# A change to a kernel

A Trainium2 kernel in Tile. Each change is traced through the code before it is run; then its result is given, and at the end why.

## The inputs

From the reference program:

~~~python
D_MODEL = 1024
BATCH = 1
SEQ = 512
DEPTH = 2
N_MIXERS = 2
EPS = 1e-6
SSM_EXPAND = 2
SSM_D_INNER = SSM_EXPAND * D_MODEL
SSM_HEAD_DIM = 64
SSM_HEADS = SSM_D_INNER // SSM_HEAD_DIM
SSM_GROUPS = 8
SSM_HEADS_PER_GROUP = SSM_HEADS // SSM_GROUPS
SSM_STATE = 128
SSM_CONV = 4
SSM_CHUNK = 128
SSM_BC_DIM = SSM_GROUPS * SSM_STATE
SSM_CONV_DIM = SSM_D_INNER + 2 * SSM_BC_DIM
SSM_IN_DIM = SSM_D_INNER + SSM_CONV_DIM + SSM_HEADS
ATT_HEAD_DIM = 64
ATT_Q_HEADS = D_MODEL // ATT_HEAD_DIM
ATT_KV_HEADS = 4
ATT_GQA = ATT_Q_HEADS // ATT_KV_HEADS
ATT_WIDTH = ATT_Q_HEADS * ATT_HEAD_DIM
ATT_KV_WIDTH = ATT_KV_HEADS * ATT_HEAD_DIM
ATT_IN_DIM = 2 * ATT_WIDTH + 2 * ATT_KV_WIDTH
WINDOW = 128
ATT_BLOCK = 128
ROPE_THETA = 500000.0
ROPE_DIM = ATT_HEAD_DIM // 4
N_SSM_LAYERS = (DEPTH + 1) // 2
N_ATT_LAYERS = DEPTH // 2
CHUNK = 64
D_CONV = D_MODEL // 2
N_CONV_GROUPS = 4
CONV_WIDTH = 31
D_POOL = D_MODEL // 2
POOL_WINDOWS = (2, 4, 8, 16)
HG_HEADS = 8
HG_DV = HG_DK
def setup_inputs(seed=0):
    out = dict(first_inputs(seed))
    for name, value in second_inputs(seed + 1).items():
        if name != "x":
            out[name + "_2"] = value
    return out
def setup_inputs(seed=0):
    import zlib
    import numpy as np
    out = dict(_drawn_inputs(seed))
    spreads = {}
    factors = {'att_sinks': 6.453,
     'cp_dw_b_2': 8.0,
     'cp_ln_g_2': 3.464,
     'cp_ln_b_2': 8.0,
     'cp_pool_scale_2': 2.769,
     'hg_gn_g_2': 3.843}
    for name, (base, spread) in spreads.items():
        noise = np.random.default_rng([zlib.crc32(name.encode()), seed]).standard_normal(out[name].shape)
        drawn = base * np.exp(spread * noise) if base else spread * noise
        out[name] = __import__('jax').numpy.asarray(drawn.astype(out[name].dtype))
    for name, factor in factors.items():
        out[name] = (out[name] * factor).astype(out[name].dtype)
    return out
~~~

## The kernel

This version passes the check below. Parts that the changes do not touch are left out, as marked.

~~~python
from contextlib import ExitStack
import numpy as np
import concourse.bass as bass
import concourse.tile as tile
from concourse import mybir
from concourse.bass_utils import run_bass_kernel_spmd
F32 = mybir.dt.float32
F32R = mybir.dt.float32r
AF = mybir.ActivationFunctionType
ALU = mybir.AluOpType
AX = mybir.AxisListType
PSUM = bass.MemoryType.PSUM
P = 128
T = 512
NK = 8
NEG = -1.0e30
# ... lines 17 to 23 left out
    def tile(self, shape, dtype, tag, name):
        banks = self.share[tag]
        b = banks[self.turn[tag] % len(banks)]
        self.turn[tag] += 1
        return self.pool.tile(shape, dtype, tag=f"bank{b}", name=name)
# ... lines 29 to 34 left out
        self.cx = cx
# ... lines 36 to 49 left out
        self.cx.nc.sync.dma_start(out=t[:, :n], in_=ap)
# ... lines 51 to 77 left out
        got = self.parts.pop(self.at)
# ... lines 79 to 85 left out
def mmk(cx, out, w, nk, xs, k0=0, first=True, last=True, m=P, a=0, half=None):
# ... lines 87 to 92 left out
def outer(cx, outs, ws, xs, half=None):
# ... lines 94 to 97 left out
def split_scaled(cx, hi, lo, x, g):
    nc = cx.nc
    nc.scalar.activation(out=hi, in_=x, func=AF.Copy, scale=g)
# ... lines 101 to 115 left out
def xpair(cx, k):
    hi = cx.cp.tile([P, T], F32R, tag=f"xh{k}", name=f"xh{k}")
    lo = cx.cp.tile([P, T], F32R, tag=f"xl{k}", name=f"xl{k}")
    return hi, lo
class Norm:
    def __init__(self, cx, n, dim, add, apart=True, quick=False):
        self.cx, self.n, self.dim, self.eng, self.apart, self.quick = cx, n, dim, add, apart, quick
# ... lines 123 to 128 left out
        cx, nc = self.cx, self.cx.nc
# ... lines 130 to 143 left out
    def columns(self, x, at, c0, n):
        for c in range(c0, c0 + n):
            self.cx.nc.tensor.matmul(
                out=self.ps[:, at + c : at + c + 1], lhsT=x[:, c * P : (c + 1) * P],
                rhs=self.cx.ones[:, 0:1], start=True, stop=True,
            )
    def begin(self, half=None, tag="mm"):
        cx = self.cx
        c0, n = (0, 4) if half is None else (2 * half, 2)
        self.ps = cx.ps.tile([P, T], F32, tag=tag, name="ss")
# ... lines 154 to 159 left out
        cx, nc = self.cx, self.cx.nc
# ... lines 161 to 168 left out
    def spread(self, half=None, tag="mm"):
        cx = self.cx
        c0, n = (0, 4) if half is None else (2 * half, 2)
        ps2 = cx.ps.tile([P, T], F32, tag=tag, name="rsb")
        for c in range(n):
            cx.nc.tensor.matmul(
                out=ps2[:, c * P : (c + 1) * P], lhsT=self.r[:, c0 + c : c0 + c + 1].to_broadcast([P, P]),
                rhs=cx.ident, start=True, stop=True,
# ... lines 177 to 182 left out
class Normed:
    def __init__(self, cx, gain):
        self.cx, self.gain = cx, gain
        self.xs = [xpair(cx, k) for k in range(NK)]
        self.rs = cx.cp.tile([P, T], F32, tag="rs", name="rs")
        self.norm = Norm(cx, NK, 1024, cx.nc.vector, apart=False)
    def split(self, k, t=slice(0, T)):
        hi, lo = self.xs[k]
        split_scaled(self.cx, hi[:, t], lo[:, t], self.cx.X[k][:, t], self.gain(k))
    def split_all(self):
        for k in range(NK):
            self.split(k)
    def squares(self):
        for k in range(NK):
            self.norm.add(self.cx.X[k])
    def factors(self, tag="mm"):
        self.norm.begin(tag=tag)
        self.norm.sums()
        self.rcol = self.norm.r
    def spread(self, tag="mm"):
        self.cx.nc.scalar.copy(self.rs, self.norm.spread(tag=tag))
def mamba(cx):
    nc, sp = cx.nc, cx.sp
    with ExitStack() as es:
        lp, ps = cx.layer(es, "l0", mm=(0, 1, 2), tr=(3, 4), cb=(5,), seg=(6,), yd=(7,))
        nm = Normed(cx, lambda k: cx.v("pre_norm", k))
        xs, rs = nm.xs, nm.rs
        nm.split_all()
        H2 = 64
        (w,) = cx.w.next()
        ww = list(cx.w.next())
        pd = ps.tile([P, T], F32, tag="mm", name="pd")
        px = ps.tile([P, T], F32, tag="mm", name="pu")
        for k in range(NK):
            mmk(cx, pd[:H2], w, 1, xs, k, k == 0, k == NK - 1, m=H2, a=k)
            mmk(cx, px, ww[0], 1, xs, k, k == 0, k == NK - 1, a=k)
        ww = list(cx.w.next())
        nm.squares()
        nm.factors("tr")
        px1 = ps.tile([P, T], F32, tag="cb", name="pu")
        mmk(cx, px1, ww.pop(0), NK, xs)
        nm.spread("tr")
        def small(tag):
            where = {"sa": "z0", "sb": "z0", "sc": "z1", "sd": "z1", "dt": "hs", "acs": "hs"}[tag]
            return lp.tile([H2, T], F32, tag=where, name=tag, bufs=2)
        x_ = small("sa")
        nc.vector.tensor_tensor(out=x_, in0=pd[:H2], in1=rs[:H2], op=ALU.mult)
        nc.vector.tensor_scalar(
            out=x_, in0=x_, scalar1=cx.v("dt_bias", 0, H2), scalar2=None, op0=ALU.add
        )
        ab = small("sb")
        nc.vector.scalar_tensor_tensor(out=ab, in0=x_, scalar=-1.0, in1=x_, op0=ALU.mult, op1=ALU.min)
        e = small("sc")
        nc.scalar.activation(out=e, in_=ab, func=AF.Exp)
        den = small("sd")
        nc.vector.tensor_scalar(out=den, in0=e, scalar1=2.0, scalar2=None, op0=ALU.add)
        nc.vector.reciprocal(out=den, in_=den)
        nc.vector.tensor_tensor(out=e, in0=e, in1=den, op=ALU.mult)
        z2 = small("sb")
        nc.vector.tensor_tensor(out=z2, in0=e, in1=e, op=ALU.mult)
        pl = small("sd")
        nc.vector.tensor_scalar(out=pl, in0=z2, scalar1=1.0 / 15, scalar2=None, op0=ALU.mult)
        for c in (13, 11, 9, 7, 5, 3, 1):
            nc.vector.scalar_tensor_tensor(
                out=pl, in0=pl, scalar=1.0 / c, in1=z2 if c > 1 else e, op0=ALU.add, op1=ALU.mult
            )
        nc.vector.tensor_scalar(out=x_, in0=x_, scalar1=0.0, scalar2=None, op0=ALU.max)
        dt = small("dt")
        nc.vector.scalar_tensor_tensor(out=dt, in0=pl, scalar=2.0, in1=x_, op0=ALU.mult, op1=ALU.add)
        ea = sp.tile([H2, 1], F32, tag="ea", name="ea")
        nc.scalar.activation(out=ea, in_=cx.v("a_log", 0, H2), func=AF.Exp)
        a = small("sc")
        nc.vector.tensor_scalar(
            out=a, in0=dt, scalar1=ea[:, 0:1], scalar2=-1.0, op0=ALU.mult, op1=ALU.mult
        )
        acs = small("acs")
        for c in range(4):
            s = slice(c * P, (c + 1) * P)
            nc.vector.tensor_tensor_scan(
                out=acs[:, s], data0=cx.ones[:H2, :], data1=a[:, s], initial=0.0,
                op0=ALU.mult, op1=ALU.add,
            )
        R = lp.tile([72, T], F32R, tag="R", name="R")
        hi64 = lp.tile([H2, T], F32R, tag="z0", name="hi64", bufs=2)
        nc.scalar.copy(hi64, acs)
        nc.scalar.copy(R[0:32], acs[0:32])
        nc.vector.tensor_tensor(
# ... lines 270 to 275 stand in the diff
            out=N[32:64], in0=hi64[32:64].bitcast(F32), in1=acs[32:64], op=ALU.subtract
        )
        scr = cx.dp.tile([8, 32, P], F32, tag="scr", name="scr")
        for r in range(2):
            nc.sync.dma_start(
                out=scr[4 * r : 4 * r + 4].rearrange("c h s -> h c s"),
                in_=N[32 * r : 32 * r + 32].bitcast(F32).rearrange("h (c s) -> h c s", c=4),
            )
        dteT = small("sc")
        for c in range(3):
            s = slice(c * P, (c + 1) * P)
            nc.scalar.activation(
                out=dteT[:32, s], in_=acs[:32, s], func=AF.Exp, scale=-1.0,
                bias=acs[:32, c * P + P - 1 : c * P + P],
            )
        cdT = sp.tile([32, 2], F32, tag="cdT", name="cdT")
        cdd = sp.tile([32, 2, 32], F32, tag="cdd", name="cdd")
        for i in range(2):
            e0 = (i + 1) * P + P - 1
            nc.scalar.activation(out=cdT[:, i : i + 1], in_=acs[:32, e0 : e0 + 1], func=AF.Exp)
            nc.vector.tensor_scalar(
                out=cdd[:, i, :], in0=cx.ident[:32, :32], scalar1=cdT[:, i : i + 1], scalar2=None, op0=ALU.mult
            )
        tok = lp.tile([P, 288], F32, tag="tok", name="tok")
        dtk = tok[:, 0:128].rearrange("p (c h) -> p c h", c=4)
        dek = tok[:, 128:224].rearrange("p (c h) -> p c h", c=3)
        cdk = tok[:, 224:288].rearrange("p (c h) -> p c h", c=2)
        def token_rows():
            pt = ps.tile([P, T], F32, tag="tr", name="pt")
            for c in range(4):
                nc.tensor.transpose(pt[:, 32 * c : 32 * c + 32], dt[:32, c * P : (c + 1) * P], cx.ident[:32, :32])
            for c in range(3):
                nc.tensor.transpose(
                    pt[:, P + 32 * c : P + 32 * c + 32], dteT[:32, c * P : (c + 1) * P], cx.ident[:32, :32]
                )
            nc.tensor.matmul(out=pt[:, 224:288], lhsT=cx.ones[:32, :], rhs=cdd, start=True, stop=True)
            nc.scalar.copy(tok, pt[:, :288])
        cw = lp.tile([P, 160], F32, tag="cw", name="cw")
        at = cx.at["conv_w"]
        nc.vector.tensor_scalar(out=cw, in0=cx.vt[:, at : at + 160], scalar1=0.5, scalar2=None, op0=ALU.mult)
        Y = [None] * 16
        ny = Norm(cx, 16, 2048, nc.gpsimd)
        G = [dict() for _ in range(8)]
        def conv(g, which, w, vt):
            if w is None:
                pu = (px, px1)[vt]
            else:
                pu = ps.tile([P, T], F32, tag="mm", name="pu")
                mmk(cx, pu, w, NK, xs)
            u = lp.tile([P, T], F32, tag="u", name="u", bufs=2)
            nc.vector.tensor_tensor(out=u, in0=pu, in1=rs, op=ALU.mult)
            o = lp.tile([P, T], F32, tag=which, name=which, bufs=2)
            nc.scalar.activation(
                out=o, in_=u, func=AF.Identity, scale=cw[:, 4 * vt + 3 : 4 * vt + 4], bias=cw[:, 128 + vt : 129 + vt]
            )
            for j in (2, 1, 0):
                d = 3 - j
                nc.vector.scalar_tensor_tensor(
                    out=o[:, d:], in0=u[:, : T - d], scalar=cw[:, 4 * vt + j : 4 * vt + j + 1], in1=o[:, d:],
                    op0=ALU.mult, op1=ALU.add,
                )
            silu(cx, nc.vector, o, u)
            G[g][which] = o
        def gate(g, i, w):
            pu = ps.tile([P, T], F32, tag="mm", name="pu")
            mmk(cx, pu, w, NK, xs)
            o = lp.tile([P, T], F32, tag=f"z{i}", name=f"z{i}", bufs=2)
            nc.vector.scalar_tensor_tensor(out=o, in0=pu, scalar=0.5, in1=rs, op0=ALU.mult, op1=ALU.mult)
            u = lp.tile([P, T], F32, tag="u", name="th", bufs=2)
            silu(cx, nc.vector, o, u)
            G[g][f"z{i}"] = o
        def inputs(g, i, w):
            if i < 2:
                conv(g, f"x{i}", w, 2 * g + i)
            elif i == 2:
                conv(g, "B", w, 16 + g)
            elif i == 3:
                conv(g, "C", w, 24 + g)
            else:
                gate(g, i - 4, w)
        def tokens(g, i):
            d = G[g]
            p_ = ps.tile([P, T], F32, tag="tr", name="tr")
            for c in range(4):
                s = slice(c * P, (c + 1) * P)
                nc.tensor.transpose(p_[:, s], d[f"x{i}"][:, s], cx.ident)
            h0 = 4 * g + 2 * i
            if i == 0:
                d["xdt"] = lp.tile([P, 4, 4, 64], F32, tag="xdt", name="xdt", bufs=2)
                d["xde"] = lp.tile([P, 3, 4, 64], F32, tag="xde", name="xde", bufs=1)
            h = slice(2 * i, 2 * i + 2)
            nc.vector.tensor_tensor(
                out=d["xdt"][:, :, h, :],
                in0=p_.rearrange("p (c h q) -> p c h q", c=4, h=2),
                in1=dtk[:, :, h0 : h0 + 2, None].to_broadcast([P, 4, 2, 64]),
                op=ALU.mult,
            )
            nc.gpsimd.tensor_tensor(
                out=d["xde"][:, :, h, :],
                in0=d["xdt"][:, 0:3, h, :],
                in1=dek[:, :, h0 : h0 + 2, None].to_broadcast([P, 3, 2, 64]),
                op=ALU.mult,
            )
        def scores(g):
            d = G[g]
            p_ = ps.tile([P, T], F32, tag="cb", name="cb")
# ... lines 382 to 391 stand in the diff
            for c in range(3):
                s = slice(c * P, (c + 1) * P)
                nc.tensor.transpose(p_[:, s], d["B"][:, s], cx.ident)
            d["bt"] = lp.tile([P, 384], F32, tag="bt", name="bt", bufs=1)
            nc.scalar.copy(d["bt"], p_[:, :384])
        def states(g):
            d = G[g]
            hs = lp.tile([P, 3, 256], F32, tag="hs", name="hs", bufs=2)
            d["hs"] = hs
            for c in range(3):
                p_ = ps.tile([P, T], F32, tag="tr", name="st")
                nc.tensor.matmul(
                    out=p_[:, :256], lhsT=d["bt"][:, c * P : (c + 1) * P], rhs=d["xde"][:, c],
                    start=True, stop=True,
                )
                if c == 0:
                    nc.scalar.copy(hs[:, 0], p_[:, :256])
                else:
                    nc.gpsimd.tensor_tensor(
                        out=hs[:, c].rearrange("p (h q) -> p h q", h=4),
                        in0=hs[:, c - 1].rearrange("p (h q) -> p h q", h=4),
                        in1=cdk[:, c - 1, 4 * g : 4 * g + 4, None].to_broadcast([P, 4, 64]),
                        op=ALU.mult,
                    )
                    nc.vector.tensor_tensor(out=hs[:, c], in0=hs[:, c], in1=p_[:, :256], op=ALU.add)
# ... lines 417 to 447 stand in the diff
            po = ps.tile([P, T], F32, tag="tr", name="yo")
            for c in range(3):
                s = slice(c * P, (c + 1) * P)
                nc.tensor.matmul(
                    out=po[:, s], lhsT=d["hs"][:, c, 64 * h0 : 64 * h0 + 128],
                    rhs=d["C"][:, (c + 1) * P : (c + 2) * P], start=True, stop=True,
                )
            nc.vector.tensor_tensor(out=eb, in0=eb, in1=po[:, :384], op=ALU.mult)
            y = lp.tile([P, T], F32, tag="y", name=f"y{t}", bufs=17)
            nc.vector.scalar_tensor_tensor(
                out=y, in0=d[f"x{i}"], scalar=cx.v("ssm_d", t), in1=d["yd"], op0=ALU.mult, op1=ALU.add
            )
            nc.gpsimd.tensor_tensor(out=y[:, P:], in0=y[:, P:], in1=eb, op=ALU.add)
            nc.vector.tensor_tensor(out=y, in0=y, in1=d[f"z{i}"], op=ALU.mult)
            ny.add(y)
            Y[t] = y
        ys = []
        def gained(n):
            for t in range(len(ys), n):
                tag = ("xh" if t < 8 else "xl") + str(t % 8)
                hi = cx.cp.tile([P, T], F32R, tag=tag, name=f"yh{t}")
                lo = lp.tile([P, T], F32R, tag="y", name=f"yl{t}", bufs=17)
                split_scaled(cx, hi, lo, Y[t], cx.v("gate_norm", t))
                ys.append((hi, lo))
        out = []
        def early(i):
            if i % 2 == 0:
                w = cx.w.next()
                p_ = ps.tile([P, T], F32, tag="mm", name="po")
                out.append((p_, w))
                mmk(cx, p_, w[0], 8, ys, 0, True, False)
            else:
                p_, w = out[-1]
                mmk(cx, p_, w[1], 6, ys, 8, False, False)
        for g in range(9):
            for i in range(6):
                if g == 0 and i < 2:
                    inputs(0, i, None)
                elif g < 8:
                    if not ww:
                        ww = list(cx.w.next())
                    inputs(g, i, ww.pop(0))
                elif i < 4:
                    if i == 0:
                        gained(14)
                    early(i)
                if g > 0:
                    q = g - 1
                    if i == 0:
                        if q == 0:
                            token_rows()
                        scores(q)
                        tokens(q, 0)
                    elif i == 1:
                        tokens(q, 1)
                        btok(q)
                        decays(q, 0)
# ... lines 505 to 520 stand in the diff
            mmk(cx, p_, w[1], 2, ys, 14, False, True, a=6)
        rsy = lp.tile([P, T], F32, tag="z0", name="rsy", bufs=2)
        nc.scalar.copy(rsy, ny.finish(tag="tr"))
        held = {}
        def product(m, half=None):
            if m < 2:
                return out[m][0]
            if m not in held:
                held[m] = cx.w.next()
            n = T if half is None else T // 2
            p_ = ps.tile([P, n], F32, tag="mm", name="po")
            for i, w in enumerate(held[m]):
                mmk(cx, p_, w, 8, ys, 8 * i, i == 0, i == 1, half=half)
            return p_
        return post_norm(cx, lp, 0, product, rsy, ["x0", "x0", "x1", "x1", "B", "B", "C", "C"], {}, ("cb", "tr"))
def post_norm(cx, lp, layer, product, rsy, tags, bufs, psum, whole=6):
    nc = cx.nc
    norm = Norm(cx, NK, 1024, nc.vector, quick=True)
    out = [
        lp.tile([P, T], F32, tag=tags[m], name=f"o{m}", bufs=bufs.get(tags[m], 2)) for m in range(NK)
    ]
    def take(m, half=None):
        p_ = product(m, half)
        t = slice(0, T) if half is None else slice(256 * half, 256 * half + 256)
        if rsy is not None:
            nc.vector.tensor_tensor(out=out[m][:, t], in0=p_, in1=rsy[:, t], op=ALU.mult)
        else:
            nc.vector.tensor_copy(out[m][:, t], p_)
        norm.add(out[m][:, t] if rsy is not None or m == NK - 1 else p_, t, m == NK - 1)
    for m in range(whole):
        take(m)
    name, col = (("pre_norm", 8), ("norm_mix", 0))[layer]
    nm = Normed(cx, lambda k: cx.v(name, col + k))
    def update(half, r):
        t = slice(256 * half, 256 * half + 256)
        for m in range(NK):
            o, x = out[m][:, t], cx.X[m][:, t]
            nc.vector.scalar_tensor_tensor(
                out=o, in0=o, scalar=cx.v("post_norm", 8 * layer + m), in1=r[:, :256], op0=ALU.mult, op1=ALU.mult
            )
            nc.vector.tensor_tensor(out=x, in0=x, in1=o, op=ALU.add)
            if m % 2:
                hi, lo = (y[:, t] for y in nm.xs[m])
                nc.scalar.activation(out=hi, in_=x, func=AF.Copy, scale=nm.gain(m))
                nc.scalar.activation(out=o, in_=x, func=AF.Copy, scale=nm.gain(m))
                nc.gpsimd.tensor_tensor(out=lo, in0=o, in1=hi.bitcast(F32), op=ALU.subtract)
            else:
                nm.split(m, t)
    rr = []
    for half in range(2):
        for m in range(whole, NK):
            take(m, half)
        norm.begin(half, tag=psum[0])
        norm.sums(half)
        rr.append(norm.spread(half, tag=psum[1]))
    for half in range(2):
        update(half, rr[half])
    return nm
def rope_tables(cx, lp, pi):
    nc = cx.nc
    TWO_PI_INV = 0.15915494309189535
    MAGIC = 12582912.0
    C1, C2, C3 = 6.28125, 1.93500518798828125e-3, 3.01992452e-7
    cosT = lp.tile([P, T], F32, tag="cosT", name="cosT")
    sinT = lp.tile([P, T], F32, tag="sinT", name="sinT")
    ang = lp.tile([P, T], F32, tag="qr", name="ang", bufs=2)
    nc.vector.tensor_copy(ang, pi)
    nc.vector.tensor_scalar(out=ang, in0=ang, scalar1=cx.v("inv", 0), scalar2=None, op0=ALU.mult)
    k = cosT
    nc.vector.tensor_scalar(out=k, in0=ang, scalar1=TWO_PI_INV, scalar2=MAGIC, op0=ALU.mult, op1=ALU.add)
    nc.vector.tensor_scalar(out=k, in0=k, scalar1=MAGIC, scalar2=None, op0=ALU.subtract)
    for c in (C1, C2, C3):
        nc.vector.scalar_tensor_tensor(out=ang, in0=k, scalar=-c, in1=ang, op0=ALU.mult, op1=ALU.add)
    nc.vector.tensor_scalar(
        out=ang, in0=ang, scalar1=3.1415925, scalar2=-3.1415925, op0=ALU.min, op1=ALU.max
    )
    nc.scalar.activation(out=sinT, in_=ang, func=AF.Sin)
    nc.vector.tensor_scalar(out=sinT, in0=sinT, scalar1=cx.v("sgn", 0), scalar2=None, op0=ALU.mult)
    nc.scalar.activation(out=cosT, in_=ang, func=AF.Sin, scale=0.5)
    nc.vector.tensor_tensor(out=cosT, in0=cosT, in1=cosT, op=ALU.mult)
    nc.vector.tensor_scalar(out=cosT, in0=cosT, scalar1=-2.0, scalar2=1.0, op0=ALU.mult, op1=ALU.add)
    return cosT, sinT
def attention(cx, nm):
    nc, sp = cx.nc, cx.sp
    with ExitStack() as es:
        lp, ps = cx.layer(es, "l1", mm=(6, 7, 1), po=(2,), tr=(3, 4), sc=(0, 5))
        cx.amask = lp.tile([P, 2, 256], F32, tag="amask", name="amask")
        pi = lp.tile([P, T], mybir.dt.int32, tag="qr", name="pi", bufs=2)
        nc.gpsimd.dma_start(out=pi, in_=cx.I["positions"].to_broadcast([P, T]))
        nc.gpsimd.dma_start(out=cx.amask, in_=cx.I["amask"])
# ... lines 611 to 613 left out
        first.append(ps.tile([P, T], F32, tag="po", name="pq"))
# ... lines 615 to 622 left out
        def value(half):
            pv = ps.tile([P, T], F32, tag="sc", name="pv")
            for b in range(2):
# ... lines 626 to 634 left out
                nc.scalar.activation(
                    out=V[:, c], in_=pv[:, 256 * b : 256 * b + 256], func=AF.Copy, scale=rcol[:, c : c + 1]
# ... lines 637 to 654 left out
        for j in range(2):
            kr = rope(first[j])
            for r in (0, 64):
# ... lines 658 to 660 left out
                nc.vector.tensor_scalar(
                    out=kh[:, :P], in0=cx.ident, scalar1=0.0, scalar2=None, op0=ALU.mult
# ... lines 663 to 696 left out
        def score(t, n):
# ... lines 698 to 703 left out
            for i in range(2):
# ... lines 705 to 709 left out
                nc.vector.tensor_tensor_reduce(
                    out=pt[:, i], in0=p_[:, i], in1=cx.amask[:, 0 if n == 0 else 1], scale=0.125,
# ... lines 712 to 715 left out
        def softmax(t):
# ... lines 717 to 720 left out
            for n in range(4):
                for i in range(2):
                    c = 2 * n + i
                    nc.scalar.activation(
                        out=d["p"][n][:, i], in_=d["p"][n][:, i], func=AF.Exp, bias=nm[:, c : c + 1],
# ... lines 726 to 729 left out
            nc.vector.tensor_tensor(
                out=es_.rearrange("p (n i) -> p n i", i=2), in0=nm.rearrange("p (n i) -> p n i", i=2),
                in1=sk[:, None, :].to_broadcast([P, 4, 2]), op=ALU.add,
            )
            nc.scalar.activation(out=es_, in_=es_, func=AF.Exp)
# ... lines 735 to 737 left out
        def values(t):
            d = D[t]
            po = ps.tile([P, T], F32, tag="po", name="po")
            for n in range(4):
# ... lines 742 to 750 left out
                for i in range(2):
                    for b in range(b0, 2):
                        nc.tensor.transpose(tr[:, b, i], pt[:, i, b * P : (b + 1) * P], cx.ident)
# ... lines 754 to 794 left out
def residual(cx, m, p_, t=slice(0, T)):
    x = cx.X[m][:, t]
    cx.nc.vector.tensor_tensor(out=x, in0=p_, in1=x, op=ALU.add)
def ffn(cx, layer, banks, out=None):
    nc = cx.nc
    with ExitStack() as es:
        lp, ps = cx.layer(es, f"ffn{layer}", mm=banks)
# ... lines 802 to 846 left out
def conv_pool(cx, nm):
    nc, sp = cx.nc, cx.sp
    with ExitStack() as es:
        lp, ps = cx.layer(es, "l2", mm=(2, 0, 5, 7, 1), conv=(3, 4), ln=(6,))
# ... lines 851 to 873 left out
        def conv(i):
# ... lines 875 to 877 left out
            for j in range(TAPS_POOL):
                tap = cx.v("dw_w", 31 * i + j)
                t = g if j == 0 else lp.tile([P, T], F32, tag="ct", name="ct", bufs=8)
                if j < TAPS_ACT:
                    nc.scalar.activation(out=t, in_=av[:, j : j + T], func=AF.Copy, scale=tap)
                else:
                    nc.gpsimd.tensor_tensor(out=t, in0=av[:, j : j + T], in1=tap.to_broadcast([P, T]), op=ALU.mult)
# ... lines 885 to 899 left out
        def conv_pe(i):
            d = D[i]
            pc = ps.tile([P, T], F32, tag="conv", name="pc")
            for j in range(31 - TAPS_PE, 31):
# ... lines 904 to 906 left out
                nc.scalar.activation(out=dh, in_=cx.ident, func=AF.Copy, scale=th[:, c])
                nc.scalar.activation(out=dl, in_=cx.ident, func=AF.Copy, scale=tl[:, c])
# ... lines 909 to 991 left out
        for i in range(4):
            nc.tensor.matmul(out=pm, lhsT=cx.ones, rhs=A[i], start=i == 0, stop=i == 3)
# ... lines 994 to 1013 left out
def hgrn(cx):
    nc, sp = cx.nc, cx.sp
    U8 = mybir.dt.uint8
    with ExitStack() as es:
        lp, ps = cx.layer(es, "l3", mm=(0, 1, 2), G=(3, 4), tr=(5, 6), po=(7,))
# ... lines 1019 to 1034 left out
        nc.gpsimd.dma_start(out=lv, in_=cx.I["lvl"])
        nc.vector.tensor_copy(
            msk.rearrange("p l (c t) -> p l c t", c=4), lv[:, :, None, :].to_broadcast([P, 8, 4, 64])
        )
        onesr = lp.tile([P, P], F32R, tag="onesr", name="onesr")
        nc.vector.tensor_copy(onesr, cx.ones)
# ... lines 1041 to 1053 left out
        nc.scalar.activation(out=e0, in_=e0, func=AF.Exp)
        nc.scalar.activation(out=lb, in_=lb, func=AF.Exp)
# ... lines 1056 to 1110 left out
        def value(j, ww):
            V = lp.tile([P, 4, 256], F32, tag="V", name="V", bufs=2)
            for half in range(2):
                pv = ps.tile([P, T], F32, tag="mm", name="pv")
                for i in range(2):
# ... lines 1116 to 1124 left out
                    nc.scalar.activation(
                        out=V[:, c], in_=pv[:, 256 * i : 256 * i + 256], func=AF.Copy, scale=rcol[:, c : c + 1]
# ... lines 1127 to 1129 left out
        def grow(h, i):
# ... lines 1131 to 1144 left out
            by = bass.AP(b.tensor, b.offset, [b.ap[0], [1, 2], [2, n], [0, hs]])
            nc.vector.tensor_tensor(out=ap(new, hs, T - hs), in0=ap(z, hs, T - hs), in1=by, op=ALU.mult)
# ... lines 1147 to 1154 left out
        def even(h):
# ... lines 1156 to 1163 left out
            nc.tensor.matmul(out=p_.rearrange("p c t -> p (c t)"), lhsT=cx.ones, rhs=qk, start=True, stop=True)
# ... lines 1165 to 1190 left out
        def states(h):
# ... lines 1192 to 1195 left out
            for c in range(3):
                s = slice(c * P, (c + 1) * P)
                nc.tensor.transpose(p_[:, s], z[:, 1, s], cx.ident)
# ... lines 1199 to 1212 left out
        def output(h):
# ... lines 1214 to 1232 left out
            nc.scalar.activation(out=sq, in_=p2, func=AF.Ln, scale=1.0 / P, bias=cx.eps[:, 0:1])
            nc.scalar.activation(out=sq, in_=sq, func=AF.Exp, scale=-0.5)
# ... lines 1235 to 1267 left out
            drain(4)
            value(j, cx.w.next())
            for h in (2 * j, 2 * j + 1):
                work.append(lambda h=h: states(h))
                work.append(lambda h=h: output(h))
            drain(7)
        for j in range(4):
            ww = cx.w.next() if j > 1 else (None, None)
            for i in range(2):
                forget(2 * j + i, ww[i])
        gates(0)
        gates(1)
        for h in range(4):
            silu(h)
        with log_set():
            heads(0)
            heads(1)
            drain(2)
            gates(2)
            drain(2)
        for h in (4, 5):
            silu(h)
        with log_set():
            heads(2)
            heads(3)
            drain(2)
            gates(3)
        for h in (6, 7):
            silu(h)
        with log_set():
            drain(len(work))
        ww = []
        for m in range(NK):
            if m % 2 == 0:
                ww = cx.w.next()
            p_ = ps.tile([P, T], F32, tag="G" if m in (3, 4) else "mm", name="po")
            mmk(cx, p_, ww[m % 2], NK, OS)
            residual(cx, m, p_)
def final_norm(cx, down, out):
    nc = cx.nc
    norm = Norm(cx, NK, 1024, nc.vector, quick=True)
    for k in range(NK - 1):
        norm.add(cx.X[k])
    w = [cx.w.next(), cx.w.next()]
    for k in range(NK - 1):
        nc.scalar.activation(out=cx.X[k], in_=cx.X[k], func=AF.Copy, scale=cx.v("final", k))
    r = cx.cp.tile([P, T], F32, tag="rs", name="rn")
    last = cx.X[NK - 1]
    for half in range(2):
        t = slice(256 * half, 256 * half + 256)
        norm.begin(half)
        residual(cx, NK - 1, down(w, half), t)
        y = cx.wp.tile([P, NK, 256], F32, tag="raw", name="y", bufs=2)
        norm.add(last[:, t], t, True)
        norm.sums(half)
        nc.scalar.activation(out=last[:, t], in_=last[:, t], func=AF.Copy, scale=cx.v("final", NK - 1))
        r_ = norm.spread(half)
        nc.scalar.copy(r[:, t], r_[:, :256])
        for k in range(NK):
            pool = k in (0, 2, 4)
            eng = nc.gpsimd if pool else nc.vector
            eng.tensor_tensor(out=y[:, k], in0=cx.X[k][:, t], in1=r[:, t] if pool else r_[:, :256], op=ALU.mult)
        n = (8, 2)[half]
        for k in range(0, NK, n):
            nc.sync.dma_start(
                out=out[k : k + n, :, t].rearrange("k p t -> p k t"), in_=y[:, k : k + n]
            )
class Vectors:
    def __init__(self):
        self.at, self.cols, self.n = {}, [], 0
    def add(self, name, a):
        self.at[name] = self.n
        self.cols.append(a)
        self.n += a.shape[1]
def columns(v):
    return np.ascontiguousarray(v).reshape(-1, P).T
def tiles_k(w):
    k, m = w.shape
    return w.reshape(k // P, P, m // P, P).transpose(2, 1, 0, 3).reshape(m // P, P, k)
def constants():
# ... lines 1348 to 1362 stand in the diff
    amask = np.where(np.stack([first, band], axis=1), f(0), f(NEG)).astype(f)
    lvl = np.zeros((P, 8, 64), f)
    same = lambda n: i[:, None] // n == i[None] // n
    lvl[:, 0] = same(1)[:, 0::2]
    lvl[:, 1] = same(2)[:, 1::2]
    for n in range(1, 7):
        late = i >> n & 1 == 1
        lvl[:, n + 1] = (same(2 << n) & ~late[:, None])[:, late]
# ... lines 1371 to 1379 stand in the diff
def pack(inp):
    a = {k: np.asarray(v) for k, v in inp.items()}
    d = dict(constants())
    vec = Vectors()
    d["xT"] = a["x"][0].T.reshape(NK, P, T)
    vec.add("pre_norm", columns(a["pre_norm"]))
    vec.add("post_norm", columns(a["post_norm"]))
    w = a["ssm_w_in"][0]
    zz, xx, bb, cc, dd = np.split(w, [2048, 4096, 5120, 6144], axis=1)
    order = []
    for g in range(8):
        s2, s1 = slice(256 * g, 256 * g + 256), slice(P * g, P * g + P)
        order += [xx[:, s2], bb[:, s1], cc[:, s1], zz[:, s2]]
    d["w0dt"] = np.concatenate([dd, dd], axis=1).reshape(NK, P, 64).transpose(1, 0, 2).reshape(P, T)
    d["w0in"] = pairs(tiles_k(np.concatenate(order, axis=1)))
    d["w0out"] = tiles_k(a["ssm_w_out"][0])
    cw = a["ssm_conv_w"][0].reshape(4, 32, P)
    vec.add("conv_w", cw.transpose(2, 1, 0).reshape(P, P))
    vec.add("conv_b", columns(a["ssm_conv_b"][0]))
    rows = lambda v: np.concatenate([v, v, v, v]).reshape(P, 1)
    vec.add("dt_bias", rows(a["ssm_dt_bias"][0]))
    vec.add("a_log", rows(a["ssm_a_log"][0]))
    vec.add("ssm_d", np.repeat(a["ssm_d"][0], 64).reshape(16, P).T)
    vec.add("gate_norm", columns(a["ssm_gate_norm"][0]))
    w = a["att_w_in"][0]
    qq, kk, vv, gg = np.split(w, [1024, 1280, 1536], axis=1)
    heads = [(t + 4 * (t // 4), t + 4 * (t // 4) + 4) for t in range(8)]
    perm = np.concatenate([np.arange(64 * h, 64 * h + 64) for p in heads for h in p])
    qt, gt = tiles_k(qq[:, perm]), tiles_k(gg[:, perm])
    qg = [qt[0], gt[0], qt[1]]
    for t in range(1, 8):
        qg += [qt[t + 1], gt[t]] if t < 7 else [gt[7]]
    qg = np.stack(qg)
    d["w1kv"] = np.stack(
        [pairs(tiles_k(kk))[0], vv.reshape(NK, P, 256).transpose(1, 0, 2).reshape(P, 2048)]
    )
    d["w1qg"] = pairs(qg)
    d["w1out"] = pairs(tiles_k(a["att_w_out"][0][perm]))
    d["positions"] = a["positions"]
    vec.add("sinks", np.broadcast_to(a["att_sinks"][0][[h for p in heads for h in p]], (P, 16)))
    inv = np.zeros((P, 1), np.float32)
    sgn = np.zeros((P, 1), np.float32)
    for r in range(P):
        if r % 64 < 16:
            inv[r] = 500000.0 ** (-(r % 8) / 8.0)
            sgn[r] = -1 if r % 64 < 8 else 1
    vec.add("inv", inv)
    vec.add("sgn", sgn)
    vec.add("norm_mix", columns(a["norm_mix_g_2"]))
    vec.add("norm_ffn", columns(a["norm_ffn_g_2"]))
    vec.add("final", columns(a["final_g_2"]))
    w = tiles_k(a["cp_w_in_2"][0])
    d["w2in"] = pairs(np.concatenate([np.stack([w[0:4], w[4:8]], axis=1).reshape(8, P, 1024), w[8:12]]))
    d["w2pool"] = a["cp_pool_w_2"][0].transpose(1, 0, 2).reshape(P, T)
    w = a["cp_w_out_2"][0]
    quads = lambda t: t.reshape(2, 4, P, T).transpose(0, 2, 1, 3).reshape(2, P, 2048)
    d["w2out"] = np.concatenate([quads(tiles_k(w[512:])), quads(tiles_k(w[:512]))])
    vec.add("dw_w", a["cp_dw_w_2"][0].reshape(31, 4, P).transpose(2, 1, 0).reshape(P, 124))
    for n in ("dw_b", "ln_g", "ln_b", "pool_scale"):
        vec.add(n, columns(a[f"cp_{n}_2"][0]))
    cnt = np.ones((P, 4, 16), np.float32)
    for g in range(4):
        n = 2 << g
        cnt[:, g, :n] = n / np.arange(1.0, n + 1)
    vec.add("cnt", cnt.reshape(P, 64))
    w = a["hg_w_in_2"][0]
    qq, ff, vv, gg = np.split(w, 4, axis=1)
    qq, ff, gg = (pairs(tiles_k(x)) for x in (qq, ff, gg))
    vv = vv.reshape(NK, P, 4, 256).transpose(2, 1, 0, 3).reshape(4, P, 2048)
    d["w3in"] = np.stack(
        [*ff, gg[0], gg[1], qq[0], vv[0], qq[1], vv[1], gg[2], qq[2], vv[2], qq[3], vv[3], gg[3]]
    )
    d["w3out"] = pairs(tiles_k(a["hg_w_out_2"][0]))
    vec.add("lb", columns(a["hg_lb_logits_2"]))
    vec.add("gn_g", columns(a["hg_gn_g_2"][0]))
    for i in range(2):
        d[f"wf{i}"] = np.stack([tiles_k(a["ffn_w3_2"][i]), tiles_k(a["ffn_w1_2"][i])], axis=2).reshape(22, P, 2048)
        w = tiles_k(a["ffn_w2_2"][i])
        d[f"wg{i}"] = w.reshape(8, P, 2, 1408).transpose(0, 2, 1, 3).reshape(16, P, 1408)
    d["vec"] = np.concatenate(vec.cols, axis=1)
    d = {k: np.ascontiguousarray(v) for k, v in d.items()}
    return d, vec
def build(tc, I, O, vec, layers=(0, 1, 2, 3)):
    cx = Ctx()
    cx.tc, cx.nc, cx.I = tc, tc.nc, I
    nc = tc.nc
    with ExitStack() as es:
        pool = lambda **k: es.enter_context(tc.tile_pool(**k))
        cx.cp = pool(name="cp", bufs=1)
        cx.wp = pool(name="wp", bufs=1)
        cx.tp = pool(name="tp", bufs=2)
        cx.sp = pool(name="sp", bufs=2)
        cx.ps = Banks(pool(name="ps", bufs=1, space=PSUM))
        cx.dp = pool(name="dp", bufs=1, space=bass.MemoryType.DRAM)
        cp = cx.cp
        cx.mhalf = cp.tile([P, 4], F32, tag="mhalf", name="mhalf")
        nc.vector.memset(cx.mhalf, -0.5)
        cx.first = cp.tile([P, 4], F32, tag="first", name="first")
        nc.scalar.square(cx.first, cx.mhalf)
# ... lines 1479 to 1487 stand in the diff
        cx.vt, cx.at = vt, vec.at
        cx.w = Weights(cx)
        if 0 in layers:
            cx.w.add(I["w0dt"], 512)
            for i in range(2):
                cx.w.add(I["w0in"][0][:, 1024 * i : 1024 * i + 1024], 1024)
            for i in range(1, 24):
                cx.w.add(I["w0in"][i], 2048, i in (2, 3))
            for i in range(8):
                cx.w.add(I["w0out"][i], 2048)
        if 1 in layers:
            for i, ap in enumerate((I["w1kv"][0], I["w1qg"][0], I["w1kv"][1], *(I["w1qg"][i] for i in range(1, 8)))):
                cx.w.add(ap, 2048, i in (0, 2))
            for i in range(4):
                cx.w.add(I["w1out"][i], 2048, i < 2)
        def add_ffn(l):
            for i in range(22):
                cx.w.add(I[f"wf{l}"][i], 2048)
            for i in range(16):
                cx.w.add(I[f"wg{l}"][i], 1408)
        if 2 in layers:
            for i in range(6):
                cx.w.add(I["w2in"][i], 2048, i == 1)
            cx.w.add(I["w2pool"], 512)
            for i in range(4):
                cx.w.add(I["w2out"][i], 2048, i == 1)
            add_ffn(0)
        if 3 in layers:
            for i in range(16):
                cx.w.add(I["w3in"][i], 2048)
            for i in range(4):
                cx.w.add(I["w3out"][i], 2048)
            add_ffn(1)
        cx.X = []
        for k in range(NK):
            t = cp.tile([P, T], F32, tag=f"x{k}", name=f"x{k}")
            if k == 0:
                cx.w._dma()
            nc.sync.dma_start(out=t, in_=I["xT"][k])
            cx.X.append(t)
            if k == 1:
# ... lines 1529 to 1536 stand in the diff
            return n
        nm = None
        if 0 in layers:
            nm = mamba(cx)
        if 1 in layers:
            nm = attention(cx, nm or entry("pre_norm", 8))
        if 2 in layers:
            conv_pool(cx, nm or entry("norm_mix", 0))
            ffn(cx, 0, (3, 4, 6, 2, 0, 5, 7, 1))
        if 3 in layers:
            hgrn(cx)
            ffn(cx, 1, (3, 4, 5, 6, 7, 0, 1, 2), O["out"])
        else:
            for k in range(NK):
                nc.sync.dma_start(out=O["out"][k], in_=cx.X[k])
def kernel(**inputs):
    import concourse.bacc as bacc
    arrays, vec = pack(inputs)
    nc = bacc.Bacc("TRN2", target_bir_lowering=False, num_devices=1)
    ins = {
        k: nc.dram_tensor(k, v.shape, mybir.dt.from_np(v.dtype), kind="ExternalInput").ap()
        for k, v in arrays.items()
    }
    outs = {"out": nc.dram_tensor("out", (NK, P, T), F32, kind="ExternalOutput").ap()}
    with tile.TileContext(nc) as tc:
        build(tc, ins, outs, vec)
    r = run_bass_kernel_spmd(nc, [arrays], core_ids=[0])
    return np.ascontiguousarray(r.results[0]["out"].reshape(NK * P, T).T)[None]
~~~

## The check

Each version is built for the chip and then run in the instruction-level simulator with its race detector on. The run must end, and the outputs must be finite and agree with the reference within bounds. A version can fail by a data race, a semaphore race, a deadlock, NaN or inf, wrong values, a read of memory that it has not written, or a refusal by the build. The simulator fills memory that was never written with NaN and refuses most reads of bytes that still belong to an earlier tile. Tile gives a tile its slot at its first write; tiles of one tag take their slots in the order in which the code first writes them, while other ready work may be reordered; a deadlock over slots is found when the kernel is built.

## Change 1, to the kernel above

~~~diff
--- before.py
+++ after.py
@@ -270,6 +270,8 @@
             out=R[32:64], in0=acs[32:64], in1=hi64[32:64].bitcast(F32), op=ALU.subtract
         )
         nc.gpsimd.dma_start(out=R[64:72], in_=cx.I["selc"])
+        selp = lp.tile([72, 32], F32R, tag="selp", name="selp")
+        nc.gpsimd.dma_start(out=selp, in_=cx.I["selp"])
         N = lp.tile([H2, T], F32R, tag="z0", name="N", bufs=2)
         nc.scalar.activation(out=N[0:32], in_=acs[0:32], func=AF.Copy, scale=-1.0)
         nc.vector.tensor_tensor(
@@ -382,10 +384,14 @@
             for c in range(4):
                 s = slice(c * P, (c + 1) * P)
                 nc.tensor.matmul(out=p_[:, s], lhsT=d["B"][:, s], rhs=d["C"][:, s], start=True, stop=True)
+            by = lambda t: t.rearrange("p (c l) -> p c l", c=4)
+            nc.vector.tensor_tensor(
+                out=by(p_), in0=by(p_), in1=cx.keep[:, None, :].to_broadcast([P, 4, P]), op=ALU.mult
+            )
             d["cb"] = p_
-            d["lt"] = lp.tile([72, 6, P], F32R, tag="lt", name="lt", bufs=2)
+            d["lt"] = lp.tile([72, 4, P], F32R, tag="lt", name="lt", bufs=2)
             nc.gpsimd.dma_start(out=d["lt"][0:64], in_=cx.I["selh"][:, g])
-            nc.gpsimd.dma_start(out=d["lt"][64:72, 0:4], in_=scr[:, 4 * g : 4 * g + 4])
+            nc.gpsimd.dma_start(out=d["lt"][64:72], in_=scr[:, 4 * g : 4 * g + 4])
         def btok(g):
             d = G[g]
             p_ = ps.tile([P, T], F32, tag="tr", name="tr")
@@ -417,31 +423,30 @@
         def decays(g, h):
             d = G[g]
             p_ = ps.tile([P, T], F32, tag="seg", name="seg")
-            nc.tensor.matmul(out=p_, lhsT=d["lt"][:, h], rhs=R, start=True, stop=False)
-            nc.tensor.matmul(
-                out=p_, lhsT=cx.identr, rhs=cx.negm[:, None, :].to_broadcast([P, 4, P]), start=False, stop=True
-            )
+            nc.tensor.matmul(out=p_, lhsT=d["lt"][:, h], rhs=R, start=True, stop=True)
             m = lp.tile([P, T], F32, tag="dec", name="dec", bufs=3)
             nc.scalar.activation(out=m, in_=p_, func=AF.Exp)
-            nc.vector.tensor_tensor(out=m, in0=m, in1=d["cb"], op=ALU.mult)
+            nc.vector.scalar_tensor_tensor(out=m, in0=m, scalar=1.0, in1=d["cb"], op0=ALU.min, op1=ALU.mult)
             d[h] = m
-        def diagonal(g, h):
+        def diagonal(g, i):
             d = G[g]
-            if h % 2 == 0:
-                d["yd"] = ps.tile([P, T], F32, tag="yd", name="yd")
-            r0 = 64 * (h % 2)
+            d["yd"] = ps.tile([P, T], F32, tag="yd", name="yd")
             for c in range(4):
                 s = slice(c * P, (c + 1) * P)
-                nc.tensor.matmul(
-                    out=d["yd"][r0 : r0 + 64, s], lhsT=d["xdt"][:, c, h], rhs=d[h][:, s], start=True, stop=True
-                )
+                for r in range(2):
+                    h = 2 * i + r
+                    nc.tensor.matmul(
+                        out=d["yd"][64 * r : 64 * r + 64, s], lhsT=d["xdt"][:, c, h], rhs=d[h][:, s],
+                        start=True, stop=True,
+                    )
         def finish(g, i):
             d = G[g]
             t = 2 * g + i
             pe = ps.tile([P, T], F32, tag="tr", name="eb")
             h0 = 2 * i
+            h1 = 4 * g + h0
             nc.tensor.matmul(
-                out=pe, lhsT=d["lt"][0:64, 4 + i], rhs=R[0:64], start=True, stop=True
+                out=pe, lhsT=selp[:, h1 : h1 + 2, None].to_broadcast([72, 2, 64]), rhs=R, start=True, stop=True
             )
             eb = lp.tile([P, 384], F32, tag="eb", name="eb", bufs=1)
             nc.scalar.activation(out=eb, in_=pe[:, P:], func=AF.Exp)
@@ -505,16 +510,14 @@
                     elif i == 2:
                         decays(q, 1)
                         states(q)
-                        diagonal(q, 0)
                     elif i == 3:
                         decays(q, 2)
-                        diagonal(q, 1)
+                        diagonal(q, 0)
                         finish(q, 0)
                     elif i == 4:
                         decays(q, 3)
-                        diagonal(q, 2)
                     else:
-                        diagonal(q, 3)
+                        diagonal(q, 1)
                         finish(q, 1)
         gained(16)
         for p_, w in out:
@@ -1348,15 +1351,16 @@
     f = np.float32
     ident = np.eye(P, dtype=f)
     i = np.arange(P)
-    negm = np.where(i[:, None] > i[None, :], f(NEG), f(0)).astype(f)
+    keep = np.where(i[:, None] > i[None, :], f(0), f(1)).astype(f)
     selc = np.zeros((8, 4, P), f)
     for c in range(4):
         selc[c, c] = selc[4 + c, c] = 1
-    selh = np.zeros((64, 8, 6, P), f)
+    selh = np.zeros((64, 8, 4, P), f)
+    selp = np.zeros((72, 32), f)
     for h in range(32):
         for r in (h, 32 + h):
             selh[r, h // 4, h % 4] = 1
-            selh[r, h // 4, 4 + h % 4 // 2, 64 * (h % 2) : 64 * (h % 2) + 64] = 1
+            selp[r, h] = 1
     j = np.arange(256)
     band = (j[None] > i[:, None]) & (j[None] <= i[:, None] + P)
     first = band & (j[None] >= P)
@@ -1371,9 +1375,10 @@
     return {
         "amask": amask,
         "lvl": lvl,
-        "cst": np.concatenate([ident, np.ones((P, P), f), negm], axis=1),
+        "cst": np.concatenate([ident, np.ones((P, P), f), keep], axis=1),
         "selc": selc.reshape(8, T),
         "selh": selh,
+        "selp": selp,
     }
 def pairs(t):
     return t.reshape(t.shape[0] // 2, 2, P, t.shape[2]).transpose(0, 2, 1, 3).reshape(t.shape[0] // 2, P, -1)
@@ -1479,9 +1484,7 @@
         vt = cp.tile([P, vec.n], F32, tag="vec", name="vec")
         nc.scalar.dma_start(out=vt, in_=I["vec"])
         cst = cp.tile([P, 384], F32, tag="cst", name="cst")
-        cx.ident, cx.ones = cst[:, 0:P], cst[:, P : 2 * P]
-        cr = cp.tile([P, 256], F32R, tag="cr", name="cr")
-        cx.identr, cx.negm = cr[:, :P], cr[:, P:]
+        cx.ident, cx.ones, cx.keep = cst[:, 0:P], cst[:, P : 2 * P], cst[:, 2 * P :]
         cx.eps = cp.tile([P, 1], F32, tag="eps", name="eps")
         nc.vector.memset(cx.eps, 1e-6)
         cx.v = lambda name, k, rows=P: vt[:rows, vec.at[name] + k : vec.at[name] + k + 1]
@@ -1529,8 +1532,6 @@
                 cx.w._dma()
             if k == 2:
                 nc.sync.dma_start(out=cst, in_=I["cst"])
-                nc.vector.tensor_copy(cr[:, :P], cst[:, 0:P])
-                nc.vector.tensor_copy(cr[:, P:], cst[:, 256:384])
         def entry(name, col):
             n = Normed(cx, lambda k: cx.v(name, col + k))
             n.split_all()
~~~

### Trace

1. Hunks in order.
 - 270: new tile `selp` [72, 32] F32R in `lp`, filled by a gpsimd DMA.
 - 382: `scores` multiplies the PSUM tile `cb` (bank 5) in place by `cx.keep`; `lt` goes from [72, 6, P] to [72, 4, P], tag `lt`, bufs 2; its second DMA writes `lt[64:72]`.
 - 417: `decays` (bank 6) loses its mask matmul, and its multiply becomes min then mult. `diagonal` (bank 7) takes i and does two heads per call. `finish` takes its stationary operand from `selp`, with K = 72.
 - 505: four diagonal calls per group become two.
 - 1348, 1371: `keep` replaces `negm`, `selh` is (64, 8, 4, P), `selp` is new.
 - 1479, 1529: the tile `cr` and its two copies go, and `cx.keep` is `cst[:, 256:384]`.

2. `selp` source and destination. `constants()` returns "selp" as float32 zeros (72, 32); `pack` does `d = dict(constants())` and `kernel` declares every array, so `I["selp"]` exists. The destination is F32R and the source F32, which the Trainium skill's DMA page counts as a cast, permitted only from GpSimd. The line is `nc.gpsimd.dma_start(out=selp, in_=cx.I["selp"])`, so the queue is legal. All 72 rows are written, once, before any `finish`, and Tile orders the DMA before its readers. Space: 128 bytes more, against 2 x 1024 less for `lt` and 1024 less for `cr`.

3. Mask orientation. `cb` is `lhsT=d["B"][:, s], rhs=d["C"][:, s]`, so rows are source positions s and columns are targets l. Does `keep` zero the right triangle? `np.where(i[:, None] > i[None, :], 0, 1)` gives 0 where row > column, the places where `negm` had -1e30. `by(p_)` is [P, 4, 128] and keep broadcasts over the four chunks, 512 columns in all. The triangles agree.

4. Legality of the in-place multiply. in0 and out are in PSUM, in1 is `cst` in SBUF. That is one PSUM tensor input and an fp32 output, so the Vector rule of at most one PSUM input holds. The four matmuls before it each have start and stop set, and nothing accumulates onto this `cb` tile afterwards. Tile orders the four PE writes, the DVE rewrite and the reads in `decays` by tile access, and same-bank pairs on two engines are serialised. The next `scores(g + 1)` uses the same bank, after the four `decays` of g in code order.

5. Who writes `cx.keep`? `nc.sync.dma_start(out=cst, in_=I["cst"])` at k == 2, with "cst" now ident, ones, keep: 384 columns, matching [P, 384]. `mamba` is called after that loop. `cx.identr` and `cx.negm` have no remaining user in the printed lines; the omitted ones cannot be checked.

6. Values without the mask matmul. `R[0:64]` holds hi and lo of acs, rows 64 to 71 the chunk selectors; `lt[64:72]` comes from `scr`, written out of `N`, whose first half is `scale=-1.0` times acs and whose second half is hi minus acs. So bank 6 holds acs[l] - acs[s]. `a` is negative, so acs falls with position. For l >= s the difference is <= 0 up to rounding, exp <= 1, and min with 1.0 leaves it or trims a rounding excess. For s > l it is positive, perhaps large: can exp overflow to inf, and inf times 0 make NaN? The order is `op0=ALU.min, op1=ALU.mult`: min(inf, 1) is 1, then 1 * 0 = 0. No NaN arises. An inf may exist in `m` between the ACT write and the DVE read if the drop over one chunk exceeds about 88. The sizes of `a_log` and `dt` are not printed, so this cannot be settled. The stated check requires finite outputs, and this inf would never reach one; a simulator that objects to any intermediate inf would object here.

7. `lt` shapes. `selh[:, g]` is [64, 4, 128] into `lt[0:64]`, [64, 4, 128]. `scr[:, 4g : 4g + 4]` is [8, 4, 128] into `lt[64:72]`, all four columns. For g = 0, 3, 7 the slices of the 32-wide dim are 0:4, 12:16, 28:32. `decays` reads `lt[:, h]`, h 0 to 3, in range and written.

8. `finish`. h1 = 4g + 2i: 0 for (0, 0), 14 for (3, 1), 30 for (7, 1), so the last slice is 30:32 of 32. The broadcast [72, 2, 64] yields 128 stationary columns: 64 for head h1, 64 for h1 + 1. `selp[r, h] = 1` for r = h and 32 + h sums hi and lo; rows 64 to 71 are zero against the finite 0/1 of selc. This equals the former 4 + i block. Contraction 72 matches R's 72 partitions from partition 0. Is a step-0 stationary operand acceptable? Norm's `spread` already issues `self.r[...].to_broadcast([P, P])` as lhsT, though its dtype is not printed. The Trainium skill gives a column-step range for fast weight load from -1,023 to 1,024, which includes 0, and excludes only FP32 from that mode; it states no ban for F32R. A three-dimensional lhsT remains a small residual question for the builder.

9. `dec` slots, bufs 3. Group q: decays 0 (i = 1), 1 (i = 2), 2 (i = 3) fill slots 0, 1, 2; `diagonal(q, 0)` then reads heads 0 and 1. decays 3 (i = 4) needs slot 0, whose reader precedes it in the code. `diagonal(q, 1)` at i = 5 reads heads 2 and 3 in slots 2 and 0. The next group's decays 0 takes slot 1, long read. No head is needed before it is made, and three live tiles are the peak, so no cycle over slots forms. In the last trip, g = 8, q = 7, the same order runs.

10. `yd`, one bank. diagonal 0 writes, `finish(q, 0)` reads `d["yd"]`, diagonal 1 takes a new tile, finish 1 reads it. Each call covers c = 0..3 and r = 0, 1, so partitions 0 to 63 and 64 to 127 of all 512 columns are written. Are the interleaved starts harmful? Each matmul starts and stops alone, so clearing bits loses no partial sum. The two halves are different column tiles with the same full-row contraction; the Trainium skill's PSUM page puts the simultaneous-write hazard on different row tiles, which do not occur here. Heads h = 2i + r index xdt 0 to 3, matching `h0 = 4 * g + 2 * i` in `tokens`.

11. Removed waits. The mask matmul's `stop=True` moved to the remaining matmul, so the group closes. The dropped copies into `cr` had as printed readers only the removed matmul.

12. Weighing. No ordering, slot, shape or value fault was found. The riskiest new access is the exp over the unmasked triangle, closed by `scalar=1.0 ... op0=ALU.min` ahead of the multiply by the zeroed `cb`; what remains is an intermediate inf being refused, and the broadcast F32R stationary operand. The forecast is that the version passes.

Verdict before the run: it passes the check (chance of passing: 77 in 100).

### Result

The version was refused by the build.

~~~text
AssertionError: matmul: the stationary operand (lhsT) lowers to [[32, 72], [1, 2], [0, 64]], which must be a [K, M] pattern with exactly one free dimension (got 3 dims including the partition dim); slice or rearrange lhsT so its free dims merge (the compiler back end: "RHS AP can only have one free dimension")
  line 1563, in kernel: build(tc, ins, outs, vec)
  line 1541, in build: nm = mamba(cx)
  line 516, in mamba: finish(q, 0)
  line 448, in finish: nc.tensor.matmul(
~~~

## Trying a fix

The message rejects the stationary operand of the matmul in `finish(q, 0)`: [[32, 72], [1, 2], [0, 64]]. These are 72 partitions one row of 32 elements apart, two heads at step 1, and 64 repeats at step 0. The new `selp[:, h1 : h1 + 2, None].to_broadcast([72, 2, 64])` produces them. Steps 1 and 0 cannot merge into one stride, and lhsT may have only one free dimension. Step 8 left this layout as a question; the broadcast in `spread` has one free dimension only. The other printed stationary slices have one as well. A repair can lay the 128 selector columns out contiguously. A Vector copy into a small tile does so and keeps one matmul and the compact `selp`; expanding the whole table would take 8192 bytes per partition.

~~~diff
--- before.py
+++ after.py
@@ -271,5 +271,5 @@
         )
         nc.gpsimd.dma_start(out=R[64:72], in_=cx.I["selc"])
-        selp = lp.tile([72, 32], F32R, tag="selp", name="selp")
+        selp = lp.tile([72, 32], F32, tag="selp", name="selp")
         nc.gpsimd.dma_start(out=selp, in_=cx.I["selp"])
         N = lp.tile([H2, T], F32R, tag="z0", name="N", bufs=2)
@@ -446,6 +446,10 @@
             h0 = 2 * i
             h1 = 4 * g + h0
+            sel = lp.tile([72, P], F32R, tag="sel", name="sel", bufs=2)
+            nc.vector.tensor_copy(
+                sel.rearrange("p (h q) -> p h q", h=2), selp[:, h1 : h1 + 2, None].to_broadcast([72, 2, 64])
+            )
             nc.tensor.matmul(
-                out=pe, lhsT=selp[:, h1 : h1 + 2, None].to_broadcast([72, 2, 64]), rhs=R, start=True, stop=True
+                out=pe, lhsT=sel, rhs=R, start=True, stop=True
             )
             eb = lp.tile([P, 384], F32, tag="eb", name="eb", bufs=1)
~~~

`sel` is contiguous [72, 128], so lhsT has one free dimension, and its zeros and ones are exact in F32R. Two slots add 1024 bytes per partition, less than the 2048 saved in `lt`. Each slot is read by the matmul right after its copy, so no slot cycle is expected. What may still show is a fault that the refusal hid, chiefly the exp over the unmasked triangle; the `min` bounds that before the multiply, so passing is likely. Chance of passing: 86 in 100.

The patched version produced NaN or inf.

~~~text
NonfiniteError: dt.float32@seg_626_set:[[512, 128], [1, 512]]_acted has 207 nonfinite elements, 0.31585693359375%
~~~

### A second try, on top of the first

The run shows that the refusal of lhsT is gone; a fault that it hid now appears. The message names a `seg` tile, [[512, 128], [1, 512]], after an activation: 207 of 65536 elements, 0.316 percent, are nonfinite. `decays` applies `AF.Exp` to `p_`, which holds acs[l] - acs[s]. The removed mask matmul had added -1e30 for s > l. Without it those differences are positive, and one above about 88 overflows float32. Step 6 foresaw this inf and step 12 left it open; `op0=ALU.min` with 1.0 runs only after the exp, too late for a check of the activation itself. A repair has to bound the exponent before `AF.Exp`. A min with 0 does so, leaves l >= s alone up to rounding, and makes the later min unnecessary; `cx.keep` still masks.

~~~diff
--- before.py
+++ after.py
@@ -426,6 +426,7 @@
             nc.tensor.matmul(out=p_, lhsT=d["lt"][:, h], rhs=R, start=True, stop=True)
             m = lp.tile([P, T], F32, tag="dec", name="dec", bufs=3)
-            nc.scalar.activation(out=m, in_=p_, func=AF.Exp)
-            nc.vector.scalar_tensor_tensor(out=m, in0=m, scalar=1.0, in1=d["cb"], op0=ALU.min, op1=ALU.mult)
+            nc.vector.tensor_scalar(out=m, in0=p_, scalar1=0.0, scalar2=None, op0=ALU.min)
+            nc.scalar.activation(out=m, in_=m, func=AF.Exp)
+            nc.vector.tensor_tensor(out=m, in0=m, in1=d["cb"], op=ALU.mult)
             d[h] = m
         def diagonal(g, i):
~~~

Every exponent is now at most 0, so the exp lies between 0 and about 1, and the masked triangle becomes a finite value times the zero in `cb`. The other printed exps of this layer take arguments that are negative or bounded, except `ea`, which is unchanged. The Vector engine now makes the first write to each `dec` slot, in the same code order and with three slots, so no cycle forms. A later hidden fault is the remaining risk. Chance of passing: 90 in 100.

The patched version passed the check.

The passing run confirms both repairs together under the check; the patched version was not run on a chip. The contiguous `sel` removes the refused operand, and the min ahead of `AF.Exp` keeps the inf from being made. The patch gives up the fused min and multiply and adds a Vector step between the matmul and the exp, plus one copy per `finish`. Whether `selp` had to become F32 was not tested alone. For the check, no other printed place needs mending.

## Why change 1 failed

Two free dims, each of count above 1, merge only if the outer step equals the inner step times the inner count. Here the repeat's step of 0 times 64 is 0, while the heads step 1. The deciding rule comes from the message: a stationary operand has exactly one free dimension. Before the change `d["lt"][0:64, 4 + i]` met it, because the host had expanded the selector into 128 contiguous columns.

The second run adds another rule: the simulator examines what an activation writes, not just the kernel's outputs. A bound placed after `AF.Exp` therefore comes too late for the check, even though by step 6's arithmetic the min and the zeroed `cb` would have kept the inf out of the product. Before the change the mask matmul put -1e30 into the triangle ahead of the exp, so it gave 0 there.

On a chip. The build refuses this version, so no program exists and nothing reaches a chip.

The trace in hindsight. Step 8 went wrong. It expanded the operand correctly, "[72, 2, 64] yields 128 stationary columns", then supported it with `self.r[...].to_broadcast([P, P])`, which has a single free dim of step 0. The column-step range cited there is a condition for fast weight load, not a statement of which patterns lhsT may have. Writing out the steps would have marked the operand as the one printed lhsT whose free dims cannot merge.

Step 6 saw the possible inf and named the checker that would object, but read "outputs must be finite" as covering the final outputs alone. Step 12 carried both open points and outweighed them with the absence of other faults. Step 7's shapes and step 3's triangle hold.

To carry over. When a change feeds a matmul's lhsT from a broadcast view, write its [step, count] pairs and see whether the free dims merge into one; a plain one-column broadcast elsewhere is no precedent for a column range with a broadcast dim behind it. And when a mask is moved behind an exp whose unmasked argument can overflow, this check needs the exponent bounded before the exp; a bound on its result comes too late.
